# Two-layer adaLN transformer block with FFNs, latent attention, linear attention and convolution

A Trainium2 kernel in Tile, and a series of changes to it. Each change is traced through the code, then its result is given.

`emit` first runs `build` on `Null` objects to record every weight piece in order, then builds the kernel, in which `g.w` hands the pieces out in that same order. Most matrix products run on TensorE over hi/lo operand pairs into PSUM tiles of tag `ps`; ScalarE and VectorE evacuate them into SBUF tiles of tags `u` (`NU` = 50 slots) and `t` (`NT` = 9 slots). Each of the two layers runs `ffn_in` and `project_ln`, then `mixer` and `project_ln`, then `ffn_in` and `project_ln` again. The modulation table has nine parts per layer; `ada_part` generators queued by `feed_parts` are advanced in small steps by `feed`, `mod_ab` reads shifts and scales from `modT`, and `load_gate` reads gates from `modD`. Semaphores follow from the order in which the code accesses tiles, so a part must be queued and advanced before the line that reads it.

## The inputs

The reference program's inputs, by name, type and shape:

~~~text
x: float32 [1, 256, 1024]
c: float32 [1, 1024]
ctx: float32 [1, 256, 1024]
c_ctx: float32 [1024]
ada_w: float32 [2, 1024, 9216]
ada_b: float32 [2, 9216]
ln_w: float32 [2, 3, 1024]
ln_b: float32 [2, 3, 1024]
ffn_w13: float32 [2, 2, 1024, 5632]
ffn_w2: float32 [2, 2, 2816, 1024]
w_in: float32 [2, 1024, 10080]
b_gate: float32 [2, 3072]
gla_decay_w: float32 [2, 2, 16, 512]
gla_decay_b: float32 [2, 2, 512]
gla_norm: float32 [2, 1024]
gla_proj: float32 [2, 1024, 1024]
conv_w: float32 [2, 3, 1024]
conv_proj: float32 [2, 1024, 1024]
mla_q_norm: float32 [2, 512]
mla_w_uq: float32 [2, 512, 1536]
mla_kv_norm: float32 [2, 256]
mla_w_ukv: float32 [2, 256, 2048]
mla_proj: float32 [2, 1024, 1024]
w_out: float32 [2, 1024, 1024]
~~~

## The kernel

This version passes the check below. Parts that the changes do not touch are left out, as marked.

~~~python
import math
from contextlib import ExitStack
import numpy as np
import concourse.bass as bass
import concourse.tile as tile
from concourse import mybir
F32 = mybir.dt.float32
F32R = mybir.dt.float32r
U32 = mybir.dt.uint32
AF = mybir.ActivationFunctionType
ALU = mybir.AluOpType
AX = mybir.AxisListType
PSUM = bass.MemoryType.PSUM
ET = mybir.EngineType
P = 128
D = 1024
DK = D // P
DFF = 2816
NFB = DFF // P
DEPTH = 2
EPS = 1e-6
ALPHA = (2.0 * DEPTH) ** 0.25
H = 4
HM = 8
C_Q, C_K, C_V, C_R, C_GLR = 0, 512, 1024, 2048, 3072
C_Z6, C_Z7, C_Z8, C_CQ, C_CKV, C_KR, C_ZG = 3104, 4128, 5152, 6176, 6688, 6944, 7008
X = slice(0, 256)
C = slice(256, 512)
# ... lines 29 to 65 left out
NCST = 10 * P + 513
class Null:
    def __getattr__(self, k):
        return self
    def __call__(self, *a, **kw):
        return self
    def __getitem__(self, i):
        return self
class Ref:
    def __init__(self, name, idx=()):
        self.name, self.idx = name, idx
    def __getitem__(self, i):
        return Ref(self.name, self.idx + (i,))
    def of(self, aps):
        ap = aps[self.name]
        for i in self.idx:
            ap = ap[i]
        return ap
NRAW, NSPL, NU, NT = 5, 3, 50, 9
AHEAD = 2
class Core:
    def __init__(self, ctx, tc, aps, plan=None):
# ... lines 88 to 97 left out
        pool = lambda name, bufs, **kw: ctx.enter_context(tc.tile_pool(name=name, bufs=bufs, **kw))
# ... lines 99 to 104 left out
    def nm(self, s):
        self.n += 1
        return f"{s}_{self.n}"
    def const(self, shape, name, dt=F32):
        return self.pc.tile(shape, dt, name=name, tag=name)
    def U(self, dt=F32, name="u"):
        return self.pu.tile([P, 512], dt, tag="u", name=self.nm(name))
    def T(self, dt=F32, name="t"):
        return self.pt.tile([P, 512], dt, tag="t", name=self.nm(name))
    def PS(self, name="ps"):
        return self.pp.tile([P, 512], F32, tag="ps", name=self.nm(name))
    def S(self, w, name="s", bufs=6):
        return self.pm.tile([P, w], F32, tag=f"{name}{w}", name=self.nm(name), bufs=bufs)
    def pairs(self, n, name):
        return [(self.U(F32R, name + "h"), self.U(F32R, name + "l")) for _ in range(n)]
    def w(self, pieces, kk, split=True):
        if self.dry:
            self.plan.append((pieces, kk, split))
            return (Null(), Null()) if split else Null()
        i = self.i
        self.i += 1
        self._ahead(i)
        t = self.spl.pop(i) if split else self.raws.pop(i)
        wd = sum(p[1] for p in self.plan[i][0])
        v = lambda a: a[:, :kk * wd].rearrange("p (k c) -> p k c", k=kk)
        return (v(t[0]), v(t[1])) if split else v(t)
    def _load_one(self, j):
        pieces, kk, split = self.plan[j]
        wd = sum(p[1] for p in pieces)
        t = self.pw.tile([P, 1024], F32, tag="raw", name=self.nm("raw"), bufs=NRAW)
# ... lines 135 to 140 left out
    def _split_one(self, j):
# ... lines 142 to 145 left out
        hi = self.pw.tile([P, 1024], F32R, tag="wh", name=self.nm("wh"))
        lo = self.pw.tile([P, 1024], F32R, tag="wl", name=self.nm("wl"))
# ... lines 148 to 150 left out
    def _load(self):
        while self.nd < len(self.plan) and len(self.raws) < NRAW:
            if self.nd not in self.spl:
                self._load_one(self.nd)
            self.nd += 1
# ... lines 156 to 174 left out
    def hold(self, n):
        if not self.dry:
            self.cap = None if n is None else self.i + n
            if n is None:
                self._ahead(self.i - 1)
# ... lines 180 to 186 left out
    def split(self, hi, lo, src, scale=None):
        nc = self.nc
        if scale is None:
            nc.scalar.activation(hi, src, AF.Copy)
            nc.vector.tensor_tensor(lo, src, hi.bitcast(F32), op=ALU.subtract)
        else:
            nc.scalar.activation(hi, src, AF.Copy, scale=scale)
            nc.vector.scalar_tensor_tensor(lo, src, scale, hi.bitcast(F32), op0=ALU.mult, op1=ALU.subtract)
    def fm(self, tiles, act, parts, group=1):
        i = 0
        whole = [slice(parts[0].start, parts[-1].stop)]
        while i < len(tiles):
            n = group if i == 0 else 1
            if n > 1:
                self.hold(n)
            ws = [(self.w(t[0], len(t[1])), t) for t in tiles[i:i + n]]
            for part in (parts if n > 1 else whole):
                for (wh, wl), (_, ks, outs, nk, tp) in ws:
                    if n > 1 and part not in tp:
                        continue
                    self.mm3([(o[:m, part], (wh[:, kk, c0:c0 + m], wl[:, kk, c0:c0 + m]),
                               (act[k][0][:, part], act[k][1][:, part]),
                               k == 0 and part.start == tp[0].start, k == nk - 1 and part.stop == tp[-1].stop)
                              for c0, m, o in outs for kk, k in enumerate(ks)], int(n > 1 and part is not parts[0]))
                    yield
                if n > 1 and part is parts[0]:
                    self.hold(None)
            i += n
    def fm_tiles(self, w, c0, nk, outs, parts, width=256):
        kk = 1024 // width
        return [([(w[k0 * P:(k0 + kk) * P, c0:c0 + width], width)], list(range(k0, k0 + kk)), outs, nk, parts)
                for k0 in range(0, nk, kk)]
    def pair_outs(self, ps):
        return [(b * P, P, p) for b, p in enumerate(ps)]
    def tm_tiles(self, w, nk, half):
        return [(w[k0 * P:(k0 + 2) * P, half * 512:(half + 1) * 512], [k0, k0 + 1]) for k0 in range(0, nk, 2)]
    def tm_mm(self, ps, op, ws, ks, tiles, nk):
        wh, wl = ws
        cols = [slice(t * P, (t + 1) * P) for t in tiles]
        self.mm3([(ps[t], (op[k][0][:, c], op[k][1][:, c]), (wh[:, kk, :], wl[:, kk, :]), k == 0, k == nk - 1)
                  for t, c in zip(tiles, cols) for kk, k in enumerate(ks)], 1)
def run_all(gen, pend=None, first=1, side=None):
    for n, _ in enumerate(gen):
        if pend and n >= first:
            pend.pop(0)()
        if side:
            side()
    while pend:
        pend.pop(0)()
def build(ctx, tc, aps, out, plan=None):
# ... lines 237 to 239 left out
    R = {n: Ref(n) for n in ("ada_w", "ffn_w13", "ffn_w2", "w_in", "gla_proj", "conv_proj", "mla_w_uq",
                             "mla_w_ukv", "mla_proj", "w_out")}
    A_ = aps
# ... lines 243 to 260 left out
    def transpose(o, i):
        pe.transpose(o, i, ident)
# ... lines 263 to 368 left out
    feeds = []
    def feed_parts(l, parts, streams=2):
        for part in parts:
            feeds.append([ada_part(l, part, streams), 8 * streams // 2 + 4])
    def feed(n):
        while n > 0 and feeds:
            try:
                next(feeds[0][0])
                feeds[0][1] -= 1
                n -= 1
            except StopIteration:
                feeds.pop(0)
    owed = [0.0]
    def feed_share(steps):
        owed[0] += sum(n for _, n in feeds) / max(steps, 1)
        n = int(owed[0])
        owed[0] -= n
        feed(n)
    def mod_ab(l, i, ln):
        t = g.pm.tile([P, 2, 8, 2], F32, tag="ab", name=g.nm("ab"), bufs=2)
        A, B = t[:, 0], t[:, 1]
        sh, sc = modT[l][:, 24 * i:24 * i + 8, :], modT[l][:, 24 * i + 8:24 * i + 16, :]
        dve.tensor_scalar(A, sc, scalar1=1.0, scalar2=None, op0=ALU.add)
        if ln is None:
            dve.tensor_copy(B, sh)
        else:
            o = (ln[0] * 3 + ln[1]) * 8
            w = vec("ln_w", o, 8).unsqueeze(2).to_broadcast([P, 8, 2])
            b = vec("ln_b", o, 8).unsqueeze(2).to_broadcast([P, 8, 2])
            dve.tensor_tensor(B, A, b, op=ALU.mult)
            dve.tensor_tensor(B, B, sh, op=ALU.add)
            dve.tensor_tensor(A, A, w, op=ALU.mult)
        return A, B
    ab0 = g.pm.tile([P, 2, 8, 2], F32, tag="ab", name=g.nm("ab"), bufs=2)
    def mod_ab0(half):
        k = slice(4 * half, 4 * half + 4)
        dve.tensor_scalar(ab0[:, 0, k], modT[0][:, 8 + 4 * half:12 + 4 * half, :], scalar1=1.0, scalar2=None, op0=ALU.add)
        dve.tensor_copy(ab0[:, 1, k], modT[0][:, k, :])
    hTh, hTl = g.const([P, 8, 512], "hTh", F32R), g.const([P, 8, 512], "hTl", F32R)
    hT = [(hTh[:, k, :], hTl[:, k, :]) for k in range(8)]
    def to_psum(z):
        bank = g.PS("zT")
        for kk in range(4):
            transpose(bank[:, kk * P:(kk + 1) * P], z[:, kk * P:(kk + 1) * P])
        return bank
    def to_hT(items, ab):
        A, B = ab
        ys = []
        for n, (bank, half, t) in enumerate(items):
            y = g.T(name="y")
            for kk in range(4):
# ... lines 420 to 422 left out
                if n % 2:
                    dve.tensor_scalar(y[:, o], bank[:, o], scalar1=sc, scalar2=sh, op0=ALU.mult, op1=ALU.add)
                else:
                    act.activation(y[:, o], bank[:, o], AF.Identity, scale=sc, bias=sh)
            ys.append(y.rearrange("p (k n) -> p k n", k=4))
        for n, (y4, (_, half, t)) in enumerate(zip(ys, items)):
            at = (slice(None), slice(half * 4, half * 4 + 4), slice(t * P, (t + 1) * P))
            h4, l4 = hTh[at], hTl[at]
# ... lines 431 to 434 left out
            dve.tensor_tensor(l4, y4, h4.bitcast(F32), op=ALU.subtract)
    parts_of = lambda tiles: [X, C] if len(tiles) == 4 else [X]
    hs = lambda half: slice(half * 512, (half + 1) * 512)
    def ln_inputs(tiles, l, i, res):
        gate, wb, rs_ = {}, {}, {}
        col = (3 * i + 2) * D
        def load_gate(half):
            for s in sorted({t // 2 for t in tiles}):
                if (s, half) not in gate:
                    gate[s, half] = g.U(name="gate")
                    sp.dma_start(gate[s, half], modD[l][s, col + half * 512:col + (half + 1) * 512].partition_broadcast(P))
        def load_wb():
            for half in range(2):
                for nm in ("ln_w", "ln_b"):
                    if (nm, half) not in wb:
                        wb[nm, half] = g.U(name=nm)
                        sp.dma_start(wb[nm, half], A_[nm][l, i, hs(half)].partition_broadcast(P))
        def load_res(t, half):
            if (t, half) not in rs_:
                rs_[t, half] = g.T(name="res")
                sp.dma_start(rs_[t, half], res(t, half))
        return gate, wb, rs_, load_gate, load_wb, load_res
    def project_ln(op, nk, wsrc, tiles, l, i, gscale, inputs, keep, ab, kept=4):
        gate, wb, rs_, load_gate, load_wb, load_res = inputs
        r, st, mvs = {}, {}, {}
        def evac(t, half, ps):
            u = r[t, half] = g.U(name="r")
            dve.scalar_tensor_tensor(u, ps, gscale, gate[t // 2, half], op0=ALU.mult, op1=ALU.mult)
            dve.scalar_tensor_tensor(u, rs_[t, half], ALPHA, u, op0=ALU.mult, op1=ALU.add)
            if half == 0:
                st[t] = g.pm.tile([P, 2, 6], F32, tag="bn", name=g.nm("bn"), bufs=5)
            dve.bn_stats(st[t][:, half, :], u)
        def stats(t):
            mv, rs = g.S(2, "mv"), g.S(1, "rs")
            dve.bn_aggr(mv, st[t])
            dve.tensor_scalar(rs, mv[:, 1:2], scalar1=EPS, scalar2=None, op0=ALU.add)
            pool.tensor_tensor(rs, rs, mhalf[:, 0:1], op=ALU.pow)
            mvs[t] = mv, rs
        def norm(t, halves=(0, 1)):
            mv, rs = mvs[t]
            for half in halves:
                u = r[t, half]
                dve.tensor_scalar(u, u, scalar1=mv[:, 0:1], scalar2=rs, op0=ALU.subtract, op1=ALU.mult)
        def renew(t, half):
            u = r[t, half]
            dve.tensor_tensor(u, u, wb["ln_w", half], op=ALU.mult)
            dve.tensor_tensor(u, u, wb["ln_b", half], op=ALU.add)
            sp.dma_start(keep(t, half), u)
        def final(t):
            mv, rs = mvs[t]
            for half in range(2):
                u = r[t, half]
                dve.scalar_tensor_tensor(u, u, mv[:, 0:1], wb["ln_w", half], op0=ALU.subtract, op1=ALU.mult)
            for half in range(2):
                u = r[t, half]
                dve.scalar_tensor_tensor(u, u, rs, wb["ln_b", half], op0=ALU.mult, op1=ALU.add)
                sp.dma_start(keep(t, half), u)
        n = len(tiles)
        ps = {t: g.PS("tm") for t in tiles}
        tl = g.tm_tiles(wsrc, nk, 0)
        for j, (src, ks) in enumerate(tl):
            w = g.w([(src, 512)], 2)
            e = j - (len(tl) - 4)
            if n == 4 and e < 0:
                feed_share(-e)
            if e == 0:
                feed(10 ** 6)
                load_gate(0)
            if 0 <= e < n:
                load_res(tiles[e], 0)
            g.tm_mm(ps, op, w, ks, tiles, nk)
        ps2 = {t: g.PS("tm") for t in tiles}
        tl = g.tm_tiles(wsrc, nk, 1)
        again = min(len(tl), 5) if n == 4 else len(tl)
        first = list(tiles)
        jobs = []
        for t in tiles:
            load_res(t, 1)
        seen = [0]
        def step(ts):
            if seen[0] == (2 if nk > 8 else 0):
                load_gate(1)
                load_wb()
            seen[0] += 1
            if first and first[0] in ts:
                t = first.pop(0)
                evac(t, 0, ps[t])
        def job():
            if jobs:
                jobs.pop(0)()
        def run(tls, ts, last=2):
            for src, ks in tls[:-last]:
                w = g.w([(src, 512)], 2)
                for t in ts:
# ... lines 529 to 531 left out
            g.hold(3)
            ws = [(g.w([(src, 512)], 2), ks) for src, ks in tls[-last:]]
            while first and first[0] in ts:
                step(ts)
            for t in ts:
# ... lines 537 to 544 left out
        def put(t, halves=(0, 1)):
            for half in halves:
                pz[t, half] = to_psum(r[t, half])
        def onward(ts, halves=(0, 1)):
            for half in halves:
                for t in ts:
                    to_hT([(pz[t, half], half, t)], ab)
        late = [lambda t=t, half=half: renew(t, half) for t in tiles[:kept] for half in range(2)]
        for src, ks in tl[:len(tl) - again]:
            g.tm_mm(ps2, op, g.w([(src, 512)], 2), ks, tiles, nk)
            step(tiles)
        a_, b_ = tiles[:2]
        tl = tl[len(tl) - again:]
        if n == 2:
            if ab is not None:
                jobs += [lambda: None] * (2 * len(tl) - 5) + [lambda: (norm(a_), put(a_))]
            run(tl, tiles, 3)
            if ab is None:
                g.hold(None)
# ... lines 564 to 571 left out
        c_, d_ = tiles[2:]
        run(tl, [a_, b_])
        g.hold(None)
        norm(a_)
        jobs += [lambda: norm(b_), lambda: None, lambda: put(a_), lambda: (onward([a_]), put(b_)), lambda: onward([b_])]
        run(tl, [c_, d_])
        g.hold(None)
        while jobs:
# ... lines 580 to 582 left out
        return [lambda: (put(c_), put(d_), onward([c_, d_]))], late
    def ffn_in(l, j, hT, tiles, gT, pend, late, opening=None):
        parts = parts_of(tiles)
        full = slice(0, parts[-1].stop)
        w13 = R["ffn_w13"][l, j]
        tiles_of = lambda c0, ps: g.fm_tiles(w13, c0, 8, g.pair_outs(ps), parts)
        psa, psg = {}, {}
        for p in range(NFB // 2):
            if p == 0 and opening is not None:
                psa[0], psg[0], psa[1] = [[g.PS("a") for _ in range(2)] for _ in range(3)]
                opening(tiles_of(0, psa[0]), tiles_of(DFF, psg[0]), tiles_of(256, psa[1]))
            else:
                tl = []
                if p not in psa:
                    psa[p] = [g.PS("a") for _ in range(2)]
                    tl += tiles_of(p * 256, psa[p])
                psg[p] = [g.PS("g") for _ in range(2)]
                tl += tiles_of(DFF + p * 256, psg[p])
                for n, _ in enumerate(g.fm(tl, hT, parts, group=3 if p == 0 and len(parts) > 1 else 1)):
                    if pend and n >= 1:
                        pend.pop(0)()
                    if late and p >= 1:
                        late.pop(0)()
                    elif p >= 2:
                        feed_share(4 * (NFB // 2 - 1 - p) + 2 - n)
            for b in range(2):
                s = g.T(name="sil")
                act.activation(s[:, full], psa[p][b][:, full], AF.Silu)
                dve.tensor_tensor(s[:, full], s[:, full], psg[p][b][:, full], op=ALU.mult)
                h, lo = g.pairs(1, "g")[0]
                g.split(h[:, full], lo[:, full], s[:, full])
                gT.append((h, lo))
        feed(10 ** 6)
    def rms_pow(dst, ss, scale, bias, w=1):
        pool.tensor_scalar(dst, ss, scalar1=scale, scalar2=bias, op0=ALU.mult, op1=ALU.add)
        pool.tensor_tensor(dst, dst, mhalf[:, :w], op=ALU.pow)
    def mla(l, hT, tiles, W, krT, psq, o_all, filler, late):
        parts = parts_of(tiles)
        full = slice(0, parts[-1].stop)
        ntq, np_ = len(tiles), len(parts)
        def renew(now):
            if late and now:
                late.pop(0)()
        cq, sqs = g.pairs(4, "cq"), []
        psk = {t: g.PS("ckv") for t in range(4)}
        pso = {t: psk[t][:, :256] for t in range(4)}
        for src, ks, _, nk, _ in g.fm_tiles(W, C_CKV, 8, None, None):
            g.tm_mm(pso, hT, g.w(src, 4), ks, range(4), 8)
            renew(True)
        psd, psr = g.PS("krd"), g.PS("krr")
        pe.matmul(psd, dup, krT, start=True, stop=True)
        pe.matmul(psr[:, :256], rotdup, krT[:, :256], start=True, stop=True)
        ckn = []
        for t in range(4):
            sq, ss, n = g.T(name="sq"), g.S(1, "ss"), g.T(name="ckvn")
            act.activation(sq[:, :256], pso[t], AF.Square, accum_out=ss)
            rms_pow(ss, ss, 1.0 / 256, EPS)
            dve.tensor_scalar(n[:, :256], pso[t], scalar1=ss, scalar2=None, op0=ALU.mult)
            ckn.append(n)
        kr, t1 = g.T(name="kr"), g.T(name="krc")
        dve.tensor_tensor(t1[:, :256], psd[:, :256], cosT, op=ALU.mult)
        dve.tensor_tensor(kr[:, :256], psr[:, :256], sinT, op=ALU.mult)
        dve.tensor_tensor(kr[:, :256], kr[:, :256], t1[:, :256], op=ALU.add)
        act.activation(kr[:, 256:], psd[:, 256:], AF.Copy)
        krh, krl = g.pairs(1, "kr")[0]
        g.split(krh, krl, kr)
        ck = g.pairs(2, "ck")
        pss = g.PS("qss")
        def latent_t():
            pskT = [g.PS("ckvT") for _ in range(2)]
            for t in range(4):
                for b in range(2):
                    transpose(pskT[b][:, t * P:(t + 1) * P], ckn[t][:, b * P:(b + 1) * P])
            for b in range(2):
                g.split(ck[b][0], ck[b][1], pskT[b], vec("mla_kv_norm", 2 * l + b))
        def cq_out(p):
            for b in range(2):
                f = 2 * p + b
                sq = g.T(name="sqq")
                act.activation(sq[:, full], psq[p][b][:, full], AF.Square)
                g.split(cq[f][0][:, full], cq[f][1][:, full], psq[p][b][:, full], vec("mla_q_norm", 4 * l + f))
                if sqs:
                    dve.tensor_tensor(sqs[0][:, full], sqs[0][:, full], sq[:, full], op=ALU.add)
                else:
                    sqs.append(sq)
        def qss():
            for t in tiles:
                pe.matmul(pss[:, t:t + 1], sqs[0][:, t * P:(t + 1) * P], ones, start=t == 0, stop=t == ntq - 1)
        cq_out(0)
        psq.append([g.PS("cq") for _ in range(2)])
        for _ in g.fm(g.fm_tiles(W, C_CQ + 256, 8, g.pair_outs(psq[1]), parts), hT, parts):
            renew(True)
        latent_t()
        cq_out(1)
        rq, nrq = g.S(4, "rq", 2), g.S(4, "nrq", 2)
        def q_scale():
            qss()
            q_scale_()
        def q_scale_():
          dve.tensor_scalar(rq[:, :ntq], pss[:, :ntq], scalar1=192.0 / 512, scalar2=192.0 * EPS, op0=ALU.mult, op1=ALU.add)
          pool.tensor_tensor(rq[:, :ntq], rq[:, :ntq], mhalf[:, :ntq], op=ALU.pow)
          dve.tensor_scalar(nrq[:, :ntq], rq[:, :ntq], scalar1=-1.0, scalar2=None, op0=ALU.mult)
        def heads(hp, d):
            psn = [g.PS("qn") for _ in range(2)]
            psr = g.PS("qr")
            rq_ = lambda w_, kk: w_[:, kk, 256:]
            for kp in range(2):
                wq = R["mla_w_uq"][l][kp * 256:(kp + 1) * 256, hp * 384:(hp + 1) * 384]
                wh, wl = g.w([(wq[:, 0:128], 128), (wq[:, 192:320], 128), (wq[:, 128:192], 64), (wq[:, 320:384], 64)], 2)
                a = [(cq[2 * kp + kk][0][:, full], cq[2 * kp + kk][1][:, full]) for kk in range(2)]
                g.mm3([(psr[:, full], (rq_(wh, kk), rq_(wl, kk)), a[kk], kp + kk == 0, kp + kk == 2) for kk in range(2)], 0)
                if kp == 1:
                    qs, t2 = g.U(name="qs"), g.U(name="qsin")
                    act.activation(qs[:, full], psr[:, full], AF.Copy)
                for j in range(2):
                    cc = slice(j * P, j * P + P)
                    g.mm3([(psn[j][:, full], (wh[:, kk, cc], wl[:, kk, cc]), a[kk], kp + kk == 0, kp + kk == 2)
                           for kk in range(2)], 0)
# ... lines 701 to 710 left out
            for j in range(2):
# ... lines 712 to 714 left out
                if j == 0:
                    pst = g.PS("qrot")
                    pe.matmul(pst[:, :256], rot2, qs[:, :256], start=True, stop=True)
                    dve.tensor_tensor(t2[:, :256], pst[:, :256], sinT, op=ALU.mult)
                    dve.tensor_tensor(qs[:, :256], qs[:, :256], cosT, op=ALU.mult)
                    dve.tensor_tensor(qs[:, :256], qs[:, :256], t2[:, :256], op=ALU.add)
                    d["qr"] = [g.U(F32R, "qr") for _ in range(2)]
                    for r, u in zip((slice(0, 64), slice(64, 128)), d["qr"]):
# ... lines 723 to 742 left out
        def score(d, j, part):
# ... lines 744 to 747 left out
            for t in ts:
                cols = slice(t * P, (t + 1) * P)
                s = g.PS("sc")[:, k0:]
                g.mm3([(s, (qn[0][:, cols], qn[1][:, cols]), (kn[0][:, k0:], kn[1][:, k0:]), True, False)], 0)
                pe.matmul(s, qr[:, cols], krh[:, k0:], start=False, stop=False)
                pe.matmul(s, qr[:, cols], krl[:, k0:], start=False, stop=True)
                mx = g.S(1, "mx")
                dve.reduce_max(mx, s, axis=AX.X)
# ... lines 756 to 763 left out
            def normalise():
                for sm, p_ in zip(sms, pn):
                    dve.reciprocal(sm, sm)
                    dve.tensor_scalar(p_[:, k0:], p_[:, k0:], scalar1=sm, scalar2=None, op0=ALU.mult)
            return pn, normalise
        def prob_t(pn, part):
            res = {}
            for kb2 in range(0 if part is X else 1, 2):
                pst = g.PS("pT")
                for kk in range(2):
                    for n, p_ in enumerate(pn):
                        c0 = kk * 256 + n * P
                        transpose(pst[:, c0:c0 + P], p_[:, kb2 * 256 + kk * P:kb2 * 256 + (kk + 1) * P])
# ... lines 777 to 801 left out
        for i in range(nu + 2):
# ... lines 803 to 825 left out
            renew(i % 2 == 1)
    def gates(l, bi, hT, tiles, W, zg):
        parts = parts_of(tiles)
        full = slice(0, parts[-1].stop)
        for b in range(8):
# ... lines 831 to 835 left out
            zg.append(th)
    def branch(l, op, proj, tiles, prev, outp, gts, zg, under=None, side=None):
        parts = parts_of(tiles)
        full = slice(0, parts[-1].stop)
        dst = None if outp is not None else tc.dram_tile([8, P, 512], F32, name=g.nm("mrg"))
        for p in range(4):
            while len(zg) < 2 * p + 2 and next(gts, gts) is None:
                pass
            if prev is not None:
                pv = []
                for b in range(2):
                    u = g.U(name="prev")
                    sp.dma_start(u[:, full], prev[2 * p + b, :, full])
                    pv.append(u)
            psp = [g.PS("pj") for _ in range(2)]
            run_all(g.fm(g.fm_tiles(proj, p * 256, 8, g.pair_outs(psp), parts), op, parts), under and [under.pop(0)], 0, side)
            ms = [g.U(name="mg") for _ in range(2)]
            for b, m in enumerate(ms):
                dve.scalar_tensor_tensor(m[:, full], zg[2 * p + b][:, full], 1.0, psp[b][:, full], op0=ALU.add, op1=ALU.mult)
                if prev is not None:
                    dve.tensor_tensor(m[:, full], m[:, full], pv[b][:, full], op=ALU.add)
            for b, m in enumerate(ms):
                if outp is not None:
                    h, lo = g.pairs(1, "m")[0]
                    g.split(h[:, full], lo[:, full], m[:, full], 0.5)
                    outp.append((h, lo))
                else:
                    pool.dma_start(dst[2 * p + b, :, full], m[:, full])
        return dst
    def conv(l, hT, tiles, W, side):
        parts = parts_of(tiles)
        full = slice(0, parts[-1].stop)
        ns = len(parts)
        r3 = lambda a_: a_[:, full].rearrange("p (s n) -> p s n", s=ns)
        ops = []
        for p in range(4):
            z = []
            ps = [g.PS("z7") for _ in range(2)]
            run_all(g.fm(g.fm_tiles(W, C_Z7 + p * 256, 8, g.pair_outs(ps), parts), hT, parts), side=side)
            for b in range(2):
                t_ = g.T(name="z7")
                act.activation(t_[:, full], ps[b][:, full], AF.Copy)
                z.append(t_)
            ps = [g.PS("z8") for _ in range(2)]
            run_all(g.fm(g.fm_tiles(W, C_Z8 + p * 256, 8, g.pair_outs(ps), parts), hT, parts), side=side)
            for b in range(2):
                y = z[b]
                u_ = g.U(name="cu")
                dve.tensor_tensor(u_[:, full], y[:, full], ps[b][:, full], op=ALU.mult)
                wv = lambda j: vec("conv_w", (l * 3 + j) * 8 + 2 * p + b)
                act.activation(y[:, full], u_[:, full], AF.Copy, scale=wv(1))
                u3, y3 = r3(u_), r3(y)
                dve.scalar_tensor_tensor(y3[:, :, 1:], u3[:, :, :255], wv(0), y3[:, :, 1:], op0=ALU.mult, op1=ALU.add)
                dve.scalar_tensor_tensor(y3[:, :, :255], u3[:, :, 1:], wv(2), y3[:, :, :255], op0=ALU.mult, op1=ALU.add)
            ps = [g.PS("z6") for _ in range(2)]
            run_all(g.fm(g.fm_tiles(W, C_Z6 + p * 256, 8, g.pair_outs(ps), parts), hT, parts), side=side)
            for b in range(2):
                y = z[b]
                dve.tensor_tensor(y[:, full], y[:, full], ps[b][:, full], op=ALU.mult)
                h, lo = g.pairs(1, "cv")[0]
                g.split(h[:, full], lo[:, full], y[:, full])
                ops.append((h, lo))
        return ops
# ... lines 899 to 929 left out
    def gla(l, hT, tiles, W, gd, yT):
# ... lines 931 to 982 left out
        def scores(t):
# ... lines 984 to 995 left out
            for hp, p4 in enumerate(p4s):
                tm = g.T(name="Tm")
                pool.memset(tm, 0.0)
                for d in range(2):
                    dve.copy_predicated(tm[:, d * 256:(d + 1) * 256].rearrange("p (h n) -> p h n", h=2),
                                        msk[d].unsqueeze(1).to_broadcast([P, 2, P]), p4[:, d])
                dve.tensor_tensor(u[:, hp * 256:(hp + 1) * 256], tm[:, :256], tm[:, 256:], op=ALU.add)
        def state(t, d):
            new = []
            for hp in range(2):
                pi = g.PS("inc")
                for hh in range(2):
                    h = 2 * hp + hh
                    pe.matmul(pi[:, hh * 256:(hh + 1) * 256], ksuf[t, d][:, h * P:(h + 1) * P], vh(t, h), start=True, stop=True)
                u = g.U(name="S")
                prev = S.get((d, t))
                if prev is None:
                    act.activation(u, pi, AF.Copy)
                else:
                    for hh in range(2):
                        h = 2 * hp + hh
                        cc = slice(hh * 256, (hh + 1) * 256)
                        dve.scalar_tensor_tensor(u[:, cc], prev[hp][:, cc], tots[t, d][:, h:h + 1], pi[:, cc], op0=ALU.mult, op1=ALU.add)
                new.append(u)
            S[d, after(d, t)] = new
        def output(t):
            ss = g.S(4, "oss")
            pos = [g.PS("go") for _ in range(2)]
            st = [d for d in range(2) if (d, t) in S]
            at = lambda h: (pos[h // 2], slice((h % 2) * 256, (h % 2 + 1) * 256))
            for h in range(H):
                po, cc = at(h)
                pe.matmul(po[:, cc], att[t][:, h * P:(h + 1) * P], vh(t, h), start=h % 2 == 0, stop=not st and h % 2 == 1)
            for h in range(H):
                po, cc = at(h)
                for d in st:
                    qe3, ke3, qx, kx, c0, c1 = work[t, d]
                    s_ = S[d, t][h // 2][:, cc]
                    last_ = h % 2 == 1 and d == st[-1]
                    pe.matmul(po[c0, cc], qe3[:, h, c0], s_, start=False, stop=last_)
                    pe.matmul(po[c1, cc], qx[:, h, :], s_, start=False, stop=last_)
            for h in range(H):
                po, cc = at(h)
                j = g.T(name="j")
                act.activation(j[:, cc], po[:, cc], AF.Square, accum_out=ss[:, h:h + 1])
            rms_pow(ss, ss, 1.0 / 256, EPS, 4)
            for h in range(H):
                cc = slice((h % 2) * 256, (h % 2 + 1) * 256)
                u = sr[t, h // 2]
                dve.scalar_tensor_tensor(u[:, cc], pos[h // 2][:, cc], ss[:, h:h + 1], u[:, cc], op0=ALU.mult, op1=ALU.mult)
# ... lines 1046 to 1059 left out
        def qk(c0, dst, toks, pp, scale):
            for t in toks:
                dst[t] = g.U(name="qkT")
            for p in range(2):
                ps = [g.PS("qk") for _ in range(2)]
                yield from g.fm(g.fm_tiles(W, c0 + p * 256, 8, g.pair_outs(ps), pp), hT, pp)
                for b in range(2):
                    h = 2 * p + b
                    for t in toks:
                        act.activation(dst[t][:, h * P:(h + 1) * P], ps[b][:, t * P:(t + 1) * P], AF.Copy, scale=scale)
        def tok(c0, toks, put):
            for half in range(2):
                ps = {t: g.PS("tok") for t in toks}
                for src, ks in g.tm_tiles(W[:, c0:c0 + D], 8, half):
                    g.tm_mm(ps, hT, g.w([(src, 512)], 2), ks, toks, 8)
                    yield
                for t in toks:
                    put(t, half, ps[t])
        def put_v(t, half, ps):
            v[t, half] = g.U(name="v")
            act.activation(v[t, half], ps, AF.Copy)
        def put_r(t, half, ps):
            u = sr[t, half] = g.U(name="sr")
            act.activation(u, ps, AF.Tanh, scale=0.5)
            dve.scalar_tensor_tensor(u, u, 1.0, ps, op0=ALU.add, op1=ALU.mult)
        todo = []
        for n, t in enumerate((2, 3, 0, 1)):
            todo.append((3 + n, lambda t=t: split_gd(t)))
            todo.append((4 + n, lambda t=t: suffix(t)))
        n = 8
        for t in (2, 3, 0, 1):
            for d in range(2):
                if t in tiles or after(d, t) is not None:
                    todo.append((n, lambda t=t, d=d: within(t, d)))
                    n += 1
            if t in tiles:
                todo.append((n, lambda t=t: scores(t)))
        for n, (t, d) in enumerate(((2, 0), (3, 1), (3, 0), (2, 1), (0, 0), (1, 1))):
            todo.append((16 + n, lambda t=t, d=d: state(t, d)))
        def gemms():
            yield from qk(C_K, kT, every, [X, C], 1.0)
            yield from qk(C_Q, qT, tiles, parts, P ** -0.5)
            yield from tok(C_V, every, put_v)
            yield from tok(C_R, tiles, put_r)
        for n, _ in enumerate(gemms()):
            took = 0
            while todo and todo[0][0] <= n and took < 2:
                todo.pop(0)[1]()
                took += 1
        rest = [f for _, f in todo]
        for t in [t for t in (2, 3) if t in tiles] + [0, 1]:
            rest.append(lambda t=t: output(t))
        def both():
            if len(tiles) == 4:
                to_yT(1)
            to_yT(0)
        rest.append(both)
        return rest
    def mixer(l, hT, tiles, m, pend, late, inputs):
        W = R["w_in"][l]
        parts = parts_of(tiles)
        ps, psq = g.PS("krglr"), [[g.PS("cq") for _ in range(2)]]
        tl = [([(W[:, C_KR:C_KR + 64], 64), (W[:, C_GLR:C_GLR + 32], 32)], list(range(8)), [(0, 96, ps)], 8, [X, C])]
        run_all(g.fm(g.fm_tiles(W, C_CQ, 8, g.pair_outs(psq[0]), parts) + tl, hT, [X, C], 3), pend)
        krT, glS = g.U(name="krT"), g.U(F32R, "glS")
        pool.memset(krT[64:, :], 0.0)
        act.activation(krT[:64, :], ps[:64, :], AF.Copy)
        act.activation(glS[64:96, :], ps[64:96, :], AF.Copy)
        act.activation(glS[0:32, :], ps[64:96, :], AF.Copy)
        dve.tensor_tensor(glS[32:64, :], ps[64:96, :], glS[64:96, :].bitcast(F32), op=ALU.subtract)
        dve.tensor_copy(glS[96:128, :], ones[96:128, :].to_broadcast([32, 512]))
        zg = [[], [], []]
        gts = [gates(l, b, hT, tiles, W, zg[b]) for b in range(3)]
        o, yT = [], []
        mla(l, hT, tiles, W, krT, psq, o, gts[2], late)
        gd = {}
        mg = branch(l, o, R["mla_proj"][l], tiles, None, None, gts[2], zg[2], decays(glS, decay_weights(l), gd))
        o.clear()
        for f in gla(l, hT, tiles, W, gd, yT):
            f()
            next(gts[0], None)
        side = lambda: feed(1)
        mg = branch(l, yT, R["gla_proj"][l], tiles, mg, None, gts[0], zg[0], side=side)
        cv = conv(l, hT, tiles, W, side)
        load_gate, load_wb, load_res = inputs[3:]
        branch(l, cv, R["conv_proj"][l], tiles, mg, m, gts[1], zg[1],
               [lambda: [load_gate(half) for half in range(2)], load_wb, lambda: [load_res(t, 0) for t in tiles]], side)
        feed(10 ** 6)
    src = {}
    for t in range(4):
        a = A_["x"][0] if t < 2 else A_["ctx"][0]
        for half in range(2):
            src[t, half] = a[(t % 2) * P:(t % 2 + 1) * P, hs(half)]
    res = lambda t, half: src[t, half]
    raw = {t: [g.U(name="x") for _ in range(2)] for t in range(4)}
    def load_x(t, half):
        sp.dma_start(raw[t][half], src[t, half])
    half_table = lambda half: ada_group(0, [512 * half, 512 * half + 256, D + 512 * half, D + 512 * half + 256])
    for n, _ in enumerate(half_table(0)):
        if n == 2:
            g.early(1)
        if n in (3, 4, 5):
            half, t0 = ((0, 0), (0, 2), (1, 0))[n - 3]
            for t in (t0, t0 + 1):
                load_x(t, half)
    def bring(ts, half):
        to_hT([(to_psum(raw[t][half]), half, t) for t in ts], (ab0[:, 0], ab0[:, 1]))
    def opening(ta, tg, tb):
        mm = lambda t, w, part, bs=(0, 1): g.mm3([(
            t[2][b][2][:, part], (w[0][:, kk, b * P:(b + 1) * P], w[1][:, kk, b * P:(b + 1) * P]),
            (hT[k][0][:, part], hT[k][1][:, part]), k == 0 and part.start == 0, k == 7 and part.stop == 512)
            for b in bs for kk, k in enumerate(t[1])], 0)
        full = slice(0, 512)
        second = half_table(1)
# ... lines 1174 to 1176 left out
        wa, wg = g.w(ta[0][0], 4), g.w(tg[0][0], 4)
        for n, (t, w, part) in enumerate(((ta, wa, X), (tg, wg, X), (ta, wa, C), (tg, wg, C))):
            mm(t[0], w, part)
            if n == 0:
# ... lines 1181 to 1194 left out
        g.hold(2)
        for t in (2, 3):
            load_x(t, 1)
        wa, wg = g.w(ta[1][0], 4), g.w(tg[1][0], 4)
        mm(ta[1], wa, X)
        bring((2, 3), 1)
        g.hold(None)
        mm(tg[1], wg, X)
        mm(ta[1], wa, C)
        mm(tg[1], wg, C)
        wb = g.w(tb[1][0], 4)
        mm(tb[1], wb, full)
        feed_parts(0, (2, 3, 4))
    pend, late = [load_small] + [lambda: None] * 3 + [small_vectors], []
    def kept(name):
        d = tc.dram_tile([512, D], F32, name=name)
        return lambda t, half: d[t * P:(t + 1) * P, hs(half)]
    for l in range(DEPTH):
        last = l == DEPTH - 1
        tiles = [0, 1, 2, 3]
        if last:
            feed_parts(l, (4,))
            feed_parts(l, (5, 6), 1)
        gT = []
        ffn_in(l, 0, hT, tiles, gT, pend, late, opening if l == 0 else None)
        k1 = kept(f"h{l}a")
        ab = mod_ab(l, 1, (l, 0))
        feed_parts(l, (7, 8) if last else (5,), 1 if last else 2)
        pend, late = project_ln(gT, NFB, R["ffn_w2"][l, 0], tiles, l, 0, 0.5, ln_inputs(tiles, l, 0, res), k1, ab,
                                2 if last else 4)
        if last:
            tiles = [0, 1]
        m = []
        inputs = ln_inputs(tiles, l, 1, k1)
        if not last:
            feed_parts(l, (6, 7, 8))
        mixer(l, hT, tiles, m, pend, late, inputs)
        k2 = kept(f"h{l}b")
        pend, late = project_ln(m, 8, R["w_out"][l], tiles, l, 1, 1.0, inputs, k2, mod_ab(l, 2, (l, 1)))
        if not last:
            feed_parts(l + 1, (0, 1, 2))
        gT = []
        ffn_in(l, 1, hT, tiles, gT, pend, late)
        if last:
            o2 = out[0]
            project_ln(gT, NFB, R["ffn_w2"][l, 1], tiles, l, 2, 0.5, ln_inputs(tiles, l, 2, k2),
                       lambda t, half: o2[t * P:(t + 1) * P, hs(half)], None)
        else:
            k3 = kept(f"h{l}c")
            ab = mod_ab(l + 1, 0, (l, 2))
            feed_parts(l + 1, (3,))
            pend, late = project_ln(gT, NFB, R["ffn_w2"][l, 1], tiles, l, 2, 0.5, ln_inputs(tiles, l, 2, k2), k3, ab)
            res = k3
    return g.plan
_INS = ["x", "c", "ctx", "c_ctx", "ada_w", "ada_b", "ln_w", "ln_b", "ffn_w13", "ffn_w2", "w_in", "b_gate",
        "gla_decay_w", "gla_decay_b", "gla_norm", "gla_proj", "conv_w", "conv_proj", "mla_q_norm", "mla_w_uq",
        "mla_kv_norm", "mla_w_ukv", "mla_proj", "w_out"]
def emit(tc, aps, out):
    plan = build(None, Null(), {n: Null() for n in aps}, Null())
    with ExitStack() as ctx, tc.manual_schedule():
        build(ctx, tc, aps, out, plan)
def kernel(**inputs):
    import concourse.bacc as bacc
    from concourse.bass_utils import run_bass_kernel_spmd
    nc = bacc.Bacc("TRN2", target_bir_lowering=False, num_devices=1)
    arrays, aps = {}, {}
    data = {n: np.ascontiguousarray(inputs[n]) for n in _INS}
    data["cst"] = shape_constants()
    for n, a in data.items():
        arrays[f"in_{n}_dram"] = a
        aps[n] = nc.dram_tensor(f"in_{n}_dram", a.shape, mybir.dt.from_np(a.dtype), kind="ExternalInput").ap()
    out = nc.dram_tensor("out_0_dram", (1, 256, D), F32, kind="ExternalOutput").ap()
# ... lines 1267 to 1271 left out
~~~

## The check

Each version is built for the chip and then run in the instruction-level simulator with its race detector on. The run must end, and the outputs must be finite and agree with the reference within bounds. A version can fail by a data race (a PSUM bank conflict among them), a semaphore race, a deadlock, NaN or inf, wrong values, a read of memory that it has not written, or a refusal by the build. The simulator fills memory that was never written with NaN and refuses most reads of bytes that still belong to an earlier tile. Tile gives a tile its slot at its first write; tiles of one tag take their slots in the order in which the code first writes them, while other ready work may be reordered; a deadlock over slots is found when the kernel is built.

## Change 1, to the kernel above

~~~diff
--- before.py
+++ after.py
@@ -1219,7 +1219,8 @@
         ffn_in(l, 0, hT, tiles, gT, pend, late, opening if l == 0 else None)
         k1 = kept(f"h{l}a")
         ab = mod_ab(l, 1, (l, 0))
-        feed_parts(l, (7, 8) if last else (5,), 1 if last else 2)
+        if last:
+            feed_parts(l, (7,), 1)
         pend, late = project_ln(gT, NFB, R["ffn_w2"][l, 0], tiles, l, 0, 0.5, ln_inputs(tiles, l, 0, res), k1, ab,
                                 2 if last else 4)
         if last:
~~~

The feed of `ada_part` before the first `project_ln` of each layer is cut to part 7 of the last layer, so the requests there for part 5 of the first layer and part 8 of the last go. Two things are to be checked: whether part 5 of `modD[0]` is written before `load_gate` reads it, and whether part 8 of `modD[1]` is written before the final `load_gate` reads it.

For layer 0 the two `half_table` calls cover columns 0 to 2D, which are parts 0 and 1. The requests left are `feed_parts(0, (2, 3, 4))` and `feed_parts(l, (6, 7, 8))`. In `mixer`, `inputs` comes from `ln_inputs(tiles, l, 1, k1)`, so `col = (3 * i + 2) * D` is 5 * D. `load_gate` runs from `under` at the first step of the last `branch` and broadcasts `modD[0][s, 5D + ...]`, 512 columns per half, to 128 partitions.

`side` and the closing `feed(10 ** 6)` can advance only queued parts, and part 5 of layer 0 is not among them. Its columns were never written, so the gate loads read NaN.

For layer 1 the requests are (0, 1, 2), (3,), (4,), (5, 6) and (7,). The final `load_gate` has i = 2 and reads from 8 * D, part 8, which is missing too. That is a second fault, but it lies in the last `project_ln` of layer 1. The `mixer` of layer 0 comes earlier, so the unwritten part 5 is met first.

Verdict: it produces NaN or inf.

Result: the version produced NaN or inf.

~~~text
NonfiniteError: modD0_99 has 65536 nan elements, 100%
~~~

## Change 2, to the kernel above

This one passes the check and is taken as given; a later change starts from it.

~~~diff
--- before.py
+++ after.py
@@ -630,8 +630,8 @@
             g.tm_mm(pso, hT, g.w(src, 4), ks, range(4), 8)
             renew(True)
         psd, psr = g.PS("krd"), g.PS("krr")
-        pe.matmul(psd, dup, krT, start=True, stop=True)
-        pe.matmul(psr[:, :256], rotdup, krT[:, :256], start=True, stop=True)
+        pe.matmul(psd, dup[:64, :], krT[:64, :], start=True, stop=True)
+        pe.matmul(psr[:, :256], rotdup[:64, :], krT[:64, :256], start=True, stop=True)
         ckn = []
         for t in range(4):
             sq, ss, n = g.T(name="sq"), g.S(1, "ss"), g.T(name="ckvn")
@@ -661,22 +661,24 @@
                 sq = g.T(name="sqq")
                 act.activation(sq[:, full], psq[p][b][:, full], AF.Square)
                 g.split(cq[f][0][:, full], cq[f][1][:, full], psq[p][b][:, full], vec("mla_q_norm", 4 * l + f))
-                if sqs:
-                    dve.tensor_tensor(sqs[0][:, full], sqs[0][:, full], sq[:, full], op=ALU.add)
-                else:
-                    sqs.append(sq)
-        def qss():
-            for t in tiles:
-                pe.matmul(pss[:, t:t + 1], sqs[0][:, t * P:(t + 1) * P], ones, start=t == 0, stop=t == ntq - 1)
+                sqs.append(sq)
+        def qss(p):
+            for b in range(2):
+                f = 2 * p + b
+                for t in tiles:
+                    pe.matmul(pss[:, t:t + 1], sqs[f][:, t * P:(t + 1) * P], ones, start=f == 0 and t == 0,
+                              stop=f == 3 and t == ntq - 1)
         cq_out(0)
         psq.append([g.PS("cq") for _ in range(2)])
-        for _ in g.fm(g.fm_tiles(W, C_CQ + 256, 8, g.pair_outs(psq[1]), parts), hT, parts):
+        for n, _ in enumerate(g.fm(g.fm_tiles(W, C_CQ + 256, 8, g.pair_outs(psq[1]), parts), hT, parts)):
+            if n == 0:
+                qss(0)
             renew(True)
         latent_t()
         cq_out(1)
         rq, nrq = g.S(4, "rq", 2), g.S(4, "nrq", 2)
         def q_scale():
-            qss()
+            qss(1)
             q_scale_()
         def q_scale_():
           dve.tensor_scalar(rq[:, :ntq], pss[:, :ntq], scalar1=192.0 / 512, scalar2=192.0 * EPS, op0=ALU.mult, op1=ALU.add)
@@ -1122,7 +1124,6 @@
         tl = [([(W[:, C_KR:C_KR + 64], 64), (W[:, C_GLR:C_GLR + 32], 32)], list(range(8)), [(0, 96, ps)], 8, [X, C])]
         run_all(g.fm(g.fm_tiles(W, C_CQ, 8, g.pair_outs(psq[0]), parts) + tl, hT, [X, C], 3), pend)
         krT, glS = g.U(name="krT"), g.U(F32R, "glS")
-        pool.memset(krT[64:, :], 0.0)
         act.activation(krT[:64, :], ps[:64, :], AF.Copy)
         act.activation(glS[64:96, :], ps[64:96, :], AF.Copy)
         act.activation(glS[0:32, :], ps[64:96, :], AF.Copy)
~~~

## Change 3, to the kernel above

~~~diff
--- before.py
+++ after.py
@@ -1106,6 +1106,10 @@
             while todo and todo[0][0] <= n and took < 2:
                 todo.pop(0)[1]()
                 took += 1
+            if len(tiles) == 2 and 8 <= n < 16:
+                if n == 8:
+                    feed_parts(l, (8,), 1)
+                feed_share(16 - n)
         rest = [f for _, f in todo]
         for t in [t for t in (2, 3) if t in tiles] + [0, 1]:
             rest.append(lambda t=t: output(t))
@@ -1122,7 +1126,6 @@
         tl = [([(W[:, C_KR:C_KR + 64], 64), (W[:, C_GLR:C_GLR + 32], 32)], list(range(8)), [(0, 96, ps)], 8, [X, C])]
         run_all(g.fm(g.fm_tiles(W, C_CQ, 8, g.pair_outs(psq[0]), parts) + tl, hT, [X, C], 3), pend)
         krT, glS = g.U(name="krT"), g.U(F32R, "glS")
-        pool.memset(krT[64:, :], 0.0)
         act.activation(krT[:64, :], ps[:64, :], AF.Copy)
         act.activation(glS[64:96, :], ps[64:96, :], AF.Copy)
         act.activation(glS[0:32, :], ps[64:96, :], AF.Copy)
~~~

A feed of part 8 is added inside `gla` for the last layer, spread over eight steps, and the memset of `krT[64:]` is removed from `mixer`. Two things are to be checked: whether every row of `krT` that the `dup` and `rotdup` matmuls read has been written, and whether the `ada_part` steps inside `gla` find free `ps` slots beside the `tok` banks.

`krT` is a [128, 512] tile of tag `u`. With the memset gone, its one write is `act.activation(krT[:64, :], ps[:64, :], AF.Copy)`, 64 of 128 rows. In `mla`, `pe.matmul(psd, dup, krT, start=True, stop=True)` contracts over all 128 partitions, and the `rotdup` matmul reads 128 rows of the first 256 columns.

The slot is not fresh. Before this `mixer`, tag `u` has had eight `x` tiles and the 22 pairs of `gT`, 44 tiles, before any `gate`, `ln_w`, `ln_b` or `r` tile: already 52 first writes for `NU` = 50 slots. Rows 64 to 127 of `krT` therefore still hold bytes of an earlier tile. No line writes them for `krT`, and the simulator refuses the read by the `dup` matmul.

The new feed is guarded by `len(tiles) == 2`, which is true only in the last layer, where `tiles = [0, 1]`. Layer 0 calls `mla` with four tiles before any `gla` runs, so if the build finds slots for these steps, the simulator meets the read of `krT` before any `ada_part` step stands beside the `tok` banks.

Verdict: it reads memory that it has not written, or goes out of bounds.

Result: the version read memory that it had not written, or went out of bounds.

~~~text
RuntimeError: Attempt to read data for sbuf tensor krT_524_3378 (id: 458) accessed memory that's potentially conflicting with
  - gl_135_927 (line 111, 
~~~

## Change 4, on top of change 2

This one passes the check and is taken as given; some later changes start from it.

~~~diff
--- before.py
+++ after.py
@@ -495,10 +495,9 @@
         for j, (src, ks) in enumerate(tl):
             w = g.w([(src, 512)], 2)
             e = j - (len(tl) - 4)
-            if n == 4 and e < 0:
-                feed_share(-e)
+            if n == 4:
+                feed_share(4 - e)
             if e == 0:
-                feed(10 ** 6)
                 load_gate(0)
             if 0 <= e < n:
                 load_res(tiles[e], 0)
@@ -1108,6 +1107,10 @@
             while todo and todo[0][0] <= n and took < 2:
                 todo.pop(0)[1]()
                 took += 1
+            if len(tiles) == 2 and 8 <= n < 16:
+                if n == 8:
+                    feed_parts(l, (8,), 1)
+                feed_share(16 - n)
         rest = [f for _, f in todo]
         for t in [t for t in (2, 3) if t in tiles] + [0, 1]:
             rest.append(lambda t=t: output(t))
@@ -1139,7 +1142,10 @@
         for f in gla(l, hT, tiles, W, gd, yT):
             f()
             next(gts[0], None)
-        side = lambda: feed(1)
+        sides = [40]
+        def side():
+            feed_share(sides[0])
+            sides[0] -= 1
         mg = branch(l, yT, R["gla_proj"][l], tiles, mg, None, gts[0], zg[0], side=side)
         cv = conv(l, hT, tiles, W, side)
         load_gate, load_wb, load_res = inputs[3:]
@@ -1228,12 +1234,13 @@
         m = []
         inputs = ln_inputs(tiles, l, 1, k1)
         if not last:
-            feed_parts(l, (6, 7, 8))
+            feed_parts(l, (5, 6, 7, 8))
+            feed_parts(l + 1, (0,))
         mixer(l, hT, tiles, m, pend, late, inputs)
         k2 = kept(f"h{l}b")
         pend, late = project_ln(m, 8, R["w_out"][l], tiles, l, 1, 1.0, inputs, k2, mod_ab(l, 2, (l, 1)))
         if not last:
-            feed_parts(l + 1, (0, 1, 2))
+            feed_parts(l + 1, (1, 2, 3))
         gT = []
         ffn_in(l, 1, hT, tiles, gT, pend, late)
         if last:
@@ -1243,7 +1250,6 @@
         else:
             k3 = kept(f"h{l}c")
             ab = mod_ab(l + 1, 0, (l, 2))
-            feed_parts(l + 1, (3,))
             pend, late = project_ln(gT, NFB, R["ffn_w2"][l, 1], tiles, l, 2, 0.5, ln_inputs(tiles, l, 2, k2), k3, ab)
             res = k3
     return g.plan
~~~

## Change 5, on top of change 4

~~~diff
--- before.py
+++ after.py
@@ -1142,10 +1142,7 @@
         for f in gla(l, hT, tiles, W, gd, yT):
             f()
             next(gts[0], None)
-        sides = [40]
-        def side():
-            feed_share(sides[0])
-            sides[0] -= 1
+        side = lambda: feed(1)
         mg = branch(l, yT, R["gla_proj"][l], tiles, mg, None, gts[0], zg[0], side=side)
         cv = conv(l, hT, tiles, W, side)
         load_gate, load_wb, load_res = inputs[3:]
@@ -1226,7 +1223,8 @@
         ffn_in(l, 0, hT, tiles, gT, pend, late, opening if l == 0 else None)
         k1 = kept(f"h{l}a")
         ab = mod_ab(l, 1, (l, 0))
-        feed_parts(l, (7, 8) if last else (5,), 1 if last else 2)
+        if last:
+            feed_parts(l, (7,), 1)
         pend, late = project_ln(gT, NFB, R["ffn_w2"][l, 0], tiles, l, 0, 0.5, ln_inputs(tiles, l, 0, res), k1, ab,
                                 2 if last else 4)
         if last:
~~~

`side` advances the feeds by one step per call again, and before the first `project_ln` only part 7 of the last layer is requested. Two things are to be checked: whether part 5 of `modD[0]`, now requested only before `mixer`, is written before the `load_gate` in the last `branch`, and whether part 8 of `modD[1]`, now requested only in `gla`, is written before its gate is loaded.

`ffn_in` ends with `feed(10 ** 6)`, and layer 0 requests nothing between that flush and its first `project_ln`. `feeds` is thus empty when `feed_parts(l, (5, 6, 7, 8))` runs, and part 5 stands first with 8 * 2 // 2 + 4 = 12 counted steps. Each `g.fm` under `side` has two tiles and yields twice: the `gla_proj` branch gives 4 * 2 = 8 calls and `conv` gives 4 * 3 * 2 = 24. `load_gate` is popped at the first step of the next branch, after 32 steps of `feed(1)`, so part 5 is written by then. The closing `feed(10 ** 6)` runs what the 40 calls leave over.

In `gla`, the two `qk` passes yield n = 0 to 7, so n = 8 to 15 are the `C_V` steps. Part 8 is queued at n = 8 with 8 counted steps, shared by divisors 8 down to 1. The flush that ends `mixer` finishes anything left. Its gate is loaded in the final `project_ln`, at `e == 0`. Part 7 is read by `mod_ab(l, 2, (l, 1))`, also after that flush.

Verdict: it passes the check.

Result: the version passed the check.

## Change 6, on top of change 4

~~~diff
--- before.py
+++ after.py
@@ -1226,7 +1226,8 @@
         ffn_in(l, 0, hT, tiles, gT, pend, late, opening if l == 0 else None)
         k1 = kept(f"h{l}a")
         ab = mod_ab(l, 1, (l, 0))
-        feed_parts(l, (7, 8) if last else (5,), 1 if last else 2)
+        if last:
+            feed_parts(l, (8,), 1)
         pend, late = project_ln(gT, NFB, R["ffn_w2"][l, 0], tiles, l, 0, 0.5, ln_inputs(tiles, l, 0, res), k1, ab,
                                 2 if last else 4)
         if last:
~~~

Before the first `project_ln`, part 8 alone is now requested for the last layer, and nothing for the first. Two things are to be checked: whether part 5 of `modD[0]` is written before the `load_gate` in the last `branch` of `mixer`, and whether every part of `modT[1]` that `mod_ab(l, 2, (l, 1))` reads has been requested and written.

Before the `mixer` of layer 0, `feed_parts(l, (5, 6, 7, 8))` and `feed_parts(l + 1, (0,))` queue five parts of 12 counted steps, 60 in all, with part 5 first. `side` divides them by 40, 39 and so on, 1.5 steps a call. The `gla_proj` branch makes 8 calls and `conv` 24, so about 48 steps are taken before `load_gate` is popped in the last `branch`. Part 5 needs 12 and is written in time.

`mod_ab(l, 2, (l, 1))` has i = 2: `sh` is columns 48 to 55 of `modT[1]`, part 6, and `sc` is columns 56 to 63, part 7. The requests for layer 1 are (0,), (1, 2, 3), (4,), (5, 6), now (8,), and (8,) again in `gla`. Part 7 is in none of them.

The `feed(10 ** 6)` that ends `mixer` finishes only queued generators. The line `dve.tensor_scalar(A, sc, scalar1=1.0, scalar2=None, op0=ALU.add)` then reads columns of `modT[1]` that nothing has written.

Verdict: it reads memory that it has not written, or goes out of bounds.

Result: the version read memory that it had not written, or went out of bounds.

~~~text
RuntimeError: Attempt to read data for sbuf tensor modT1_96 (id: 16) accessed memory that's uninitialized
~~~

## Change 7, on top of change 4

~~~diff
--- before.py
+++ after.py
@@ -629,8 +629,8 @@
             g.tm_mm(pso, hT, g.w(src, 4), ks, range(4), 8)
             renew(True)
         psd, psr = g.PS("krd"), g.PS("krr")
-        pe.matmul(psd, dup[:64, :], krT[:64, :], start=True, stop=True)
-        pe.matmul(psr[:, :256], rotdup[:64, :], krT[:64, :256], start=True, stop=True)
+        pe.matmul(psd, dup, krT, start=True, stop=True)
+        pe.matmul(psr[:, :256], rotdup, krT[:, :256], start=True, stop=True)
         ckn = []
         for t in range(4):
             sq, ss, n = g.T(name="sq"), g.S(1, "ss"), g.T(name="ckvn")
@@ -1226,7 +1226,8 @@
         ffn_in(l, 0, hT, tiles, gT, pend, late, opening if l == 0 else None)
         k1 = kept(f"h{l}a")
         ab = mod_ab(l, 1, (l, 0))
-        feed_parts(l, (7, 8) if last else (5,), 1 if last else 2)
+        if last:
+            feed_parts(l, (7,), 1)
         pend, late = project_ln(gT, NFB, R["ffn_w2"][l, 0], tiles, l, 0, 0.5, ln_inputs(tiles, l, 0, res), k1, ab,
                                 2 if last else 4)
         if last:
~~~

The `dup` and `rotdup` matmuls contract over all 128 partitions of `krT` again, and before the first `project_ln` only part 7 of the last layer is requested. Two things are to be checked: whether parts 5 of `modD[0]` and 8 of `modD[1]` are written before `load_gate` reads them, and whether all rows of `krT` are written before these matmuls read them.

Part 5 of layer 0 is still queued by `feed_parts(l, (5, 6, 7, 8))` before `mixer`, first in an empty list. Sixty counted steps over 40 `side` calls give 1.5 a call, and 32 calls precede `load_gate`, so its 12 steps fit. Part 8 of layer 1 is queued in `gla` at n = 8, and the `feed(10 ** 6)` that ends `mixer` completes it before the final `load_gate`. Both gates are served.

The version it starts from has no memset of `krT[64:]`. The only write is `act.activation(krT[:64, :], ps[:64, :], AF.Copy)`, 64 rows. `pe.matmul(psd, dup, krT, start=True, stop=True)` now reads 128 rows, and the `rotdup` matmul does so for 256 columns.

Tag `u` has 50 slots, and the eight `x` tiles and 44 `gT` tiles of layer 0 have already gone through them, so rows 64 to 127 still carry an earlier tile's bytes. The simulator refuses that read in the `mla` of layer 0, before either gate is loaded.

Verdict: it reads memory that it has not written, or goes out of bounds.

Result: the version read memory that it had not written, or went out of bounds.

~~~text
RuntimeError: Attempt to read data for sbuf tensor krT_509_3305 (id: 444) accessed memory that's potentially conflicting with
  - gl_135_927 (line 111, 
~~~

## Change 8, to the kernel above

~~~diff
--- before.py
+++ after.py
@@ -630,8 +630,8 @@
             g.tm_mm(pso, hT, g.w(src, 4), ks, range(4), 8)
             renew(True)
         psd, psr = g.PS("krd"), g.PS("krr")
-        pe.matmul(psd, dup, krT, start=True, stop=True)
-        pe.matmul(psr[:, :256], rotdup, krT[:, :256], start=True, stop=True)
+        pe.matmul(psd, dup[:64, :], krT[:64, :], start=True, stop=True)
+        pe.matmul(psr[:, :256], rotdup[:64, :], krT[:64, :256], start=True, stop=True)
         ckn = []
         for t in range(4):
             sq, ss, n = g.T(name="sq"), g.S(1, "ss"), g.T(name="ckvn")
~~~

The two matmuls that read `krT` now contract over its first 64 partitions, with `dup` and `rotdup` sliced alike; the memset of `krT[64:]` stays. Two things are to be checked: whether the rows of `dup` and `rotdup` from 64 on contributed nothing to `psd` and `psr`, and whether the 64-row matmuls still write all 128 partitions of `psd` and `psr` that are read later.

`mixer` writes `krT` in two lines: `pool.memset(krT[64:, :], 0.0)` and `act.activation(krT[:64, :], ps[:64, :], AF.Copy)`. The full contraction added, for each output, 64 products of rows 64 to 127 of `dup` or `rotdup` with those zeros. The constants are finite, since `psd` and `psr` were finite in the passing kernel, so these products were zero and the sums over the first 64 rows are the whole result. The memset now has no reader in these matmuls and does no harm.

The Trainium skill's page on TensorE gives a matmul as `lhsT.T @ rhs`, so the output partitions are the columns of the stationary operand. `dup[:64, :]` and `rotdup[:64, :]` cut rows and keep all columns, and the unsliced matmul already filled all 128 partitions of `psd` from those columns. Both operands start at partition 0 and span the same 64 rows. `psd` gets 512 columns and `psr[:, :256]` gets 256, each with `start=True`. The later reads are `psd[:, :256]`, `psd[:, 256:]` and `psr[:, :256]`, all written.

Verdict: it passes the check.

Result: the version passed the check.
